# A change to a kernel

A Trainium2 kernel in Tile. Each change is traced through the code before it is run; then its result is given, and at the end why.

## The inputs

From the reference program:

~~~python
D_MODEL = 1024
BATCH = 1
SEQ = 1024
DEPTH = 1
D_MIX = D_MODEL
D_GM = D_MIX // 4
D_RG = D_MIX // 2
D_FT = D_MIX - D_GM - D_RG
GM_HEADS = 4
GM_HEAD_DIM = D_GM // GM_HEADS
GM_CHUNK = 128
RG_HEADS = 8
RG_HEAD_DIM = D_RG // RG_HEADS
RG_CONV = 4
RG_CONV_LEFT = 2
RG_C = 8.0
FT_GROUPS = 4
FT_GROUP_DIM = D_FT // FT_GROUPS
D_FF = 4 * D_MODEL
D_IN = 2 * D_GM + 2 * D_RG + D_FT
SPLITS = (D_GM, 2 * D_GM, 2 * D_GM + D_RG, 2 * D_GM + 2 * D_RG)
EPS = 1e-6
kernel_name = "hybrid_gmlp_rglru_fnet_encoder"
_drawn_inputs = setup_inputs
def setup_inputs(seed: int = 0) -> dict:
    key = jax.random.key(seed)
    ks = jax.random.split(key, 26)
    f32 = jnp.float32
    def nrm(k, shape, scale):
        return jax.random.normal(k, shape, f32) * scale
    def gain(k, shape):
        return 1.0 + 0.05 * jax.random.normal(k, shape, f32)
    u = jax.random.uniform(ks[17], (DEPTH, 2, RG_HEADS, RG_HEAD_DIM), f32, minval=0.9, maxval=0.999)
    a_base = u ** (1.0 / RG_C)
    rg_lam = jnp.log(a_base) - jnp.log1p(-a_base)
    return {
        "x": nrm(ks[0], (BATCH, SEQ, D_MODEL), 1.0),
        "c": nrm(ks[1], (BATCH, D_MODEL), 1.0),
        "w_ada": nrm(ks[2], (DEPTH, D_MODEL, 6 * D_MODEL), 0.5 * D_MODEL ** -0.5),
        "b_ada": nrm(ks[3], (DEPTH, 6 * D_MODEL), 0.01),
        "g_pre_mix": gain(ks[4], (DEPTH, D_MODEL)),
        "g_post_mix": gain(ks[5], (DEPTH, D_MODEL)),
        "w_in": nrm(ks[6], (DEPTH, D_MODEL, D_IN), D_MODEL ** -0.5),
        "gm_ln_g": gain(ks[7], (DEPTH, D_GM)),
        "gm_ln_b": nrm(ks[8], (DEPTH, D_GM), 0.01),
        "gm_w_s": nrm(ks[9], (DEPTH, GM_HEADS, GM_CHUNK, GM_CHUNK), GM_CHUNK ** -0.5),
        "gm_b_s": gain(ks[10], (DEPTH, GM_HEADS, GM_CHUNK)),
        "rg_conv_w": nrm(ks[11], (DEPTH, RG_CONV, D_RG), RG_CONV ** -0.5),
        "rg_conv_b": nrm(ks[12], (DEPTH, D_RG), 0.01),
        "rg_w_a": nrm(ks[13], (DEPTH, 2, RG_HEADS, RG_HEAD_DIM, RG_HEAD_DIM), RG_HEAD_DIM ** -0.5),
        "rg_b_a": nrm(ks[14], (DEPTH, 2, RG_HEADS, RG_HEAD_DIM), 0.01),
        "rg_w_x": nrm(ks[15], (DEPTH, 2, RG_HEADS, RG_HEAD_DIM, RG_HEAD_DIM), RG_HEAD_DIM ** -0.5),
        "rg_b_x": nrm(ks[16], (DEPTH, 2, RG_HEADS, RG_HEAD_DIM), 0.01),
        "rg_lam": rg_lam,
        "ft_w": nrm(ks[18], (DEPTH, FT_GROUPS, FT_GROUP_DIM, FT_GROUP_DIM), FT_GROUP_DIM ** -0.5),
        "ft_b": nrm(ks[19], (DEPTH, FT_GROUPS, FT_GROUP_DIM), 0.01),
        "g_mix_out": gain(ks[20], (DEPTH, D_MIX)),
        "w_out": nrm(ks[21], (DEPTH, D_MIX, D_MODEL), D_MIX ** -0.5),
        "g_pre_ff": gain(ks[22], (DEPTH, D_MODEL)),
        "g_post_ff": gain(ks[23], (DEPTH, D_MODEL)),
        "w_ff1": nrm(ks[24], (DEPTH, D_MODEL, D_FF), D_MODEL ** -0.5),
        "w_ff2": nrm(ks[25], (DEPTH, D_FF, D_MODEL), D_FF ** -0.5),
    }
def setup_inputs(seed=0):
    import zlib
    import numpy as np
    out = dict(_drawn_inputs(seed))
    spreads = {}
    factors = {'b_ada': 3.545,
     'g_pre_mix': 3.517,
     'g_post_mix': 3.531,
     'gm_ln_g': 33.548,
     'gm_ln_b': 64.0,
     'gm_b_s': 33.654,
     'rg_conv_b': 8.0,
     'rg_b_a': 64.0,
     'rg_b_x': 63.607,
     'ft_b': 39.466,
     'g_mix_out': 3.935,
     'g_pre_ff': 3.621,
     'g_post_ff': 3.984}
    for name, (base, spread) in spreads.items():
        noise = np.random.default_rng([zlib.crc32(name.encode()), seed]).standard_normal(out[name].shape)
        drawn = base * np.exp(spread * noise) if base else spread * noise
        out[name] = __import__('jax').numpy.asarray(drawn.astype(out[name].dtype))
    for name, factor in factors.items():
        out[name] = (out[name] * factor).astype(out[name].dtype)
    return out
~~~

## The kernel

This version passes the check below. Parts that the changes do not touch are left out, as marked.

~~~python
from contextlib import nullcontext
import concourse.bass as bass
import concourse.tile as tile
from concourse import mybir
from concourse._compat import with_exitstack
F32 = mybir.dt.float32
F32R = mybir.dt.float32r
AF = mybir.ActivationFunctionType
ALU = mybir.AluOpType
PSUM = bass.MemoryType.PSUM
MUL, ADD, SUB = ALU.mult, ALU.add, ALU.subtract
D = 1024
S = 1024
DFF = 4096
NK = 8
EPS = 1e-6
HALF = ((0, 512), (512, 1024))
PV = {}
_n = 0
for _name, _w in (("b_ada", 48), ("g_pre_mix", 8), ("g_post_mix", 8), ("g_pre_ff", 8), ("g_post_ff", 8),
                  ("g_mix_out", 8), ("conv_w", 16), ("conv_b", 4), ("b_a", 8), ("b_x", 8), ("lam", 8),
                  ("ft_b", 2), ("ln_g", 2), ("ln_b", 2)):
    PV[_name] = (_n, _w)
    _n += _w
NPV = _n
@with_exitstack
def trunk(ctx, tc, xT, c, pv, ident, w_ada, w_k, w_in, w_v, gates, k1, k2, k3, gmft, w_out, w_ff1, w_ff2, out):
    nc = tc.nc
    const = ctx.enter_context(tc.tile_pool(name="const", bufs=1))
    pool = ctx.enter_context(tc.tile_pool(name="pool", bufs=20))
    psum = ctx.enter_context(tc.tile_pool(name="psum", bufs=8, space=PSUM))
    dram = ctx.enter_context(tc.tile_pool(name="dram", bufs=1, space=bass.MemoryType.DRAM))
    V, A, G, T = nc.vector, nc.scalar, nc.gpsimd, nc.tensor
    def tt(name, dt=F32, n=1024):
        return pool.tile([128, n], dt, tag="t", name=name)
    def th(name, dt=F32, n=512):
        return pool.tile([128, n], dt, tag="h", name=name, bufs=7)
    def pb(name="pb"):
        return psum.tile([128, 512], F32, tag="b", name=name)
    def pa(name="pa"):
        return [pb(name), pb(name)]
    def act2(out, ps, func, **kw):
        for h, (a, b) in enumerate(HALF):
            A.activation(out=out[:, a:b], in_=ps[h], func=func, **kw)
    def ctile(name, n, dt=F32, bufs=1):
        return const.tile([128, n], dt, name=name, tag=name, bufs=bufs)
    pvt = ctile("pvt", NPV)
    idt = ctile("idt", 128)
    ones = ctile("ones", 128)
    eps = ctile("eps", 1)
    mod = ctile("mod", 48)
    ab = ctile("ab", 56)
    sp = ctile("sp", 64)
    HL = const.tile([128, 8, 2, 1024], F32R, name="HL", tag="HL")
    big = const.tile([128, 8, 1024], F32, name="big", tag="big")
    x1d = dram.tile([8, 128, 1024], F32, name="x1d", tag="x1d")
    a1, b1, a2, b2, g1, g2, bp1 = (ab[:, i * 8:i * 8 + 8] for i in range(7))
    def col(name, i, n=1):
        a = PV[name][0] + i
        return pvt[:, a:a + n]
    clock = [0.0]
    tasks = []
    busy = [False]
    class Task:
        def __init__(self, gen, delay):
            self.gen, self.at, self.done = gen, clock[0] + delay, False
            tasks.append(self)
        def step(self):
            busy[0] = True
            try:
                self.at = clock[0] + (next(self.gen) or 0.0)
            except StopIteration:
                self.done = True
                tasks.remove(self)
            busy[0] = False
    def spawn(gen, delay=0.0):
        return Task(gen, delay)
    def pump():
        if busy[0]:
            return
        n = 0
        while n < 64:
            due = [t for t in tasks if t.at <= clock[0]]
            if not due:
                return
            min(due, key=lambda t: t.at).step()
            n += 1
    def join(*ts):
        for t in ts:
            while not t.done:
                t.step()
    pe = [None]
    def behind():
        return tc.issue_after(pe[0]) if pe[0] is not None else nullcontext()
    def mm(o, w, x, start, stop, more=False):
        pe[0] = T.matmul(o, w, x, start=start, stop=stop, skip_group_check=more).ins
        n = 1
        for d in o.shape[1:]:
            n *= d
        clock[0] += n / 2400.0 * (4 if w.dtype == F32 else 1)
    def mm3(outs, wh, wl, xs, start, stop, more=False):
        n = len(outs)
        for i in range(n):
            mm(outs[i], wh, xs[i][0], start, False, more)
        for i in range(n):
            mm(outs[i], wh, xs[i][1], False, False, more)
        for i in range(n):
            mm(outs[i], wl, xs[i][0], False, stop, more)
        pump()
    def load(src, n=1024, name="raw", tag="r"):
        r = pool.tile([128, n], F32, tag=tag, name=name, bufs={"r": 4}.get(tag))
        nc.sync.dma_start(out=r, in_=src)
        return r
    def split(src, n=1024, hi=None, lo=None, eng=None):
        hi = tt("hi", F32R, n) if hi is None else hi
        lo = tt("lo", F32R, n) if lo is None else lo
        A.copy(hi, src)
        (eng or V).tensor_tensor(out=lo, in0=src, in1=hi, op=SUB)
        return hi, lo
    wlist = []
    for m in (0, 1, 4, 5):
        wlist.append((("in", m), w_in[m], G))
    for i in range(2):
        wlist.append((("v", i), w_v[i], G))
    for m in (6, 7):
        wlist.append((("in", m), w_in[m], G))
    KO = (6, 7, 0, 1, 2, 3, 4, 5)
    for k in KO:
        wlist.append((("out", k), w_out[k], G))
    for f in range(4):
        wlist.append((("1", f), w_ff1[f], V))
    for b in (0, 1):
        for f in (2 * b, 2 * b + 1):
            wlist.append((("2", f), w_ff2[f], V))
    for f in (30, 31):
        wlist.append((("2", f), w_ff2[f], V))
    windex = {key: i for i, (key, _, _) in enumerate(wlist)}
    wtile, wpos = {}, [0]
    def prep_to(i):
        while wpos[0] <= min(i, len(wlist) - 1):
            key, src, eng = wlist[wpos[0]]
            wtile[key] = split(load(src, tag="r"), eng=eng)
            wpos[0] += 1
    def want(key, ahead=2):
        prep_to(windex[key] + ahead)
        return wtile[key]
    def hx(k, a, b):
        return HL[:, k, 0, a:b], HL[:, k, 1, a:b]
    def rstd(ss, n, dst, w=512):
        c = w // 128
        with behind():
            for i in range(c):
                mm(dst[:, i:i + 1], ss[:, i * 128:(i + 1) * 128], ones[:, 0:1], True, True)
        sd = ctile("sd", 8, bufs=4)
        dg = ctile("dg", 512)
        A.activation(out=sd[:, 0:c], in_=dst[:, 0:c], func=AF.Sqrt, scale=1.0 / n, bias=eps)
        V.reciprocal(sd[:, 4:4 + c], sd[:, 0:c])
        V.tensor_tensor(out=dg[:, 0:w].rearrange("p (i j) -> p i j", i=c),
                        in0=idt.unsqueeze(1).to_broadcast([128, c, 128]),
                        in1=sd[:, 4:4 + c].unsqueeze(2).to_broadcast([128, c, 128]), op=MUL)
        yield 2.6
        with behind():
            mm(dst[:, 0:w], ones, dg[:, 0:w], True, True)
    def run(gen):
        for _ in gen:
            pass
    nc.sync.dma_start(out=pvt, in_=pv)
    cond = tt("cond")
    nc.sync.dma_start(out=cond, in_=c)
    G.memset(ones, 1.0)
    G.memset(eps, EPS)
    def load_x(hh, m):
        a, b = HALF[hh]
        nc.sync.dma_start(out=big[:, m:m + 2, a:b], in_=xT[m:m + 2, :, a:b].rearrange("m p s -> p m s"))
    for m in range(0, 8, 2):
        load_x(0, m)
        if m == 0:
            nc.sync.dma_start(out=idt, in_=ident)
    sg = tt("sg")
    A.activation(out=sg, in_=cond, func=AF.Tanh, scale=0.5)
    V.tensor_scalar(out=sg, in0=sg, scalar1=1.0, scalar2=0.5, op0=ADD, op1=MUL)
    V.tensor_tensor(out=cond, in0=cond, in1=sg, op=MUL)
    def xsum(hh, m, ss, eng):
        a, b = HALF[hh]
        for k in (m, m + 1):
            if k == 0:
                A.activation(out=ss, in_=big[:, k, a:b], func=AF.Square)
                continue
            sq = th("sq")
            A.activation(out=sq, in_=big[:, k, a:b], func=AF.Square)
            eng.tensor_tensor(out=ss, in0=ss, in1=sq, op=ADD)
    wr, ar, wka, wkb = {}, {}, {}, {}
    def stage_load(k):
        wr[k] = load(w_k[k], 768, "wkr", "r")
        ar[k] = (load(w_ada[8 + k], tag="t"), load(w_ada[k], tag="t"))
    def stage_mod(k):
        r1, r0 = ar.pop(k)
        G.tensor_tensor(out=r0, in0=r0, in1=cond, op=MUL)
        V.scalar_tensor_tensor(out=r1, in0=r1, scalar=1.0, in1=cond, op0=MUL, op1=MUL,
                               accum_out=mod[:, 8 + k:9 + k])
        V.scalar_tensor_tensor(out=a1[:, k:k + 1], in0=mod[:, 8 + k:9 + k], scalar=bp1[:, k:k + 1],
                               in1=col("g_pre_mix", k), op0=ADD, op1=MUL)
        raw = wr.pop(k)
        if k % 2 == 0:
            wka[k // 2] = tt("wka", F32R)
        wa, wb = wka[k // 2], tt("wkb", F32R)
        o = (k % 2) * 512
        split(raw[:, 0:256], 256, wa[:, o:o + 256], wa[:, o + 256:o + 512])
        split(raw[:, 256:768], 512, wb[:, 0:512], wb[:, 512:1024])
        wkb[k] = wb
        A.activation(out=r0, in_=r0, func=AF.Copy, accum_out=mod[:, k:k + 1])
        V.tensor_scalar(out=b1[:, k:k + 1], in0=mod[:, k:k + 1], scalar1=col("b_ada", k), scalar2=None, op0=ADD)
    def stage_h(k, hh, rx):
        a, b = HALF[hh]
        xk = big[:, k, a:b]
        V.scalar_tensor_tensor(out=xk, in0=xk, scalar=a1[:, k:k + 1], in1=rx[hh], op0=MUL, op1=MUL)
        A.activation(out=HL[:, k, 0, a:b], in_=xk, func=AF.Identity, bias=b1[:, k:k + 1])
        V.scalar_tensor_tensor(out=HL[:, k, 1, a:b], in0=xk, scalar=b1[:, k:k + 1], in1=HL[:, k, 0, a:b],
                               op0=ADD, op1=SUB)
    def kw(k, m):
        if m < 2:
            o = (k % 2) * 512 + m * 128
            return wka[k // 2][:, o:o + 128], wka[k // 2][:, o + 256:o + 384]
        o = (m - 2) * 128
        return wkb[k][:, o:o + 128], wkb[k][:, o + 512:o + 640]
    def stage_mm(k, hh, ps, ms):
        for m in ms:
            mm3([ps[m]], *kw(k, m), [hx(k, *HALF[hh])], k == 0, k == 7)
    rx = pa("rx")
    ss0 = th("ss")
    for m in range(0, 8, 2):
        xsum(0, m, ss0, V)
    stage_load(0)
    stage_load(1)
    V.tensor_scalar(out=bp1, in0=col("b_ada", 8, 8), scalar1=1.0, scalar2=None, op0=ADD)
    run(rstd(ss0, D, rx[0]))
    stage_mod(0)
    stage_h(0, 0, rx)
    stage_load(2)
    stage_mod(1)
    ss1 = th("ss")
    ps = [pb("zk%d" % i) for i in range(6)]
    def evac_z(m, ps, hh, eng):
        a, b = HALF[hh]
        src = ps[m]
        if eng is A:
            A.copy(big[:, 2 + m, a:b], src)
        else:
            V.tensor_copy(big[:, 2 + m, a:b], src)
    for k in range(8):
        stage_mm(k, 0, ps, range(6))
# ... lines 252 to 261 left out
        if k == 6:
            run(rstd(ss1, D, rx[1]))
    def consts():
        lam = col("lam", 0, 8)
        V.tensor_scalar(out=s0, in0=lam, scalar1=-1.0, scalar2=None, op0=MUL)
        V.tensor_tensor(out=s1, in0=lam, in1=s0, op=ALU.max)
        A.activation(out=s2, in_=s1, func=AF.Exp, scale=-1.0)
        V.tensor_scalar(out=s1, in0=s2, scalar1=2.0, scalar2=None, op0=ADD)
        V.reciprocal(s1, s1)
        V.tensor_tensor(out=s1, in0=s1, in1=s2, op=MUL)
        V.tensor_tensor(out=s2, in0=s1, in1=s1, op=MUL)
        V.tensor_scalar(out=s3, in0=s2, scalar1=2.0 / 19, scalar2=2.0 / 17, op0=MUL, op1=ADD)
        for q in (15, 13, 11, 9, 7, 5, 3, 1):
            V.tensor_tensor(out=s3, in0=s3, in1=s2, op=MUL)
            V.tensor_scalar(out=s3, in0=s3, scalar1=2.0 / q, scalar2=None, op0=ADD)
        V.tensor_tensor(out=s3, in0=s3, in1=s1, op=MUL)
        V.tensor_scalar(out=s0, in0=s0, scalar1=0.0, scalar2=None, op0=ALU.max)
        V.tensor_tensor(out=s3, in0=s3, in1=s0, op=ADD)
        V.tensor_scalar(out=m4, in0=s3, scalar1=-4.0, scalar2=None, op0=MUL)
        V.tensor_scalar(out=p2, in0=s3, scalar1=2.0, scalar2=None, op0=MUL)
        V.tensor_scalar(out=bah, in0=col("b_a", 0, 8), scalar1=0.5, scalar2=None, op0=MUL)
        V.tensor_scalar(out=bxh, in0=col("b_x", 0, 8), scalar1=0.5, scalar2=None, op0=MUL)
# ... lines 284 to 301 left out
    def ada(blk):
        r = load(w_ada[blk], tag="r")
        V.scalar_tensor_tensor(out=r, in0=r, scalar=1.0, in1=cond, op0=MUL, op1=MUL,
                               accum_out=mod[:, blk:blk + 1])
    def vec(dst, blk, gname, one):
        V.tensor_tensor(out=dst, in0=mod[:, blk:blk + 8], in1=col("b_ada", blk, 8), op=ADD)
        if one:
            V.tensor_scalar(out=dst, in0=dst, scalar1=1.0, scalar2=None, op0=ADD)
        if gname:
            V.tensor_tensor(out=dst, in0=dst, in1=col(gname, 0, 8), op=MUL)
    def ada_all():
        for blk in range(16, 48):
            ada(blk)
            yield 2.6
        vec(g1, 16, "g_post_mix", False)
        vec(b2, 24, None, False)
        vec(a2, 32, "g_pre_ff", True)
        vec(g2, 40, "g_post_ff", False)
    def z_mm(m, halves=(0, 1), p=None, ahead=2):
        wh, wl = want(("in", m), ahead)
        p = pa("z") if p is None else p
        for k in range(8):
            cs = slice(k * 128, k * 128 + 128)
            mm3([p[h] for h in halves], wh[:, cs], wl[:, cs],
                [hx(k, *HALF[h]) for h in halves], k == 0, k == 7)
        return p
    xr_t, xs_t = {}, {}
    def conv(t):
        z = big[:, 2 + t, :]
        xr = tt("xr")
        V.tensor_scalar(out=xr, in0=z, scalar1=col("conv_w", 8 + t), scalar2=col("conv_b", t), op0=MUL, op1=ADD)
        for k, (o0, o1, i0, i1) in ((0, (2, 1024, 0, 1022)), (1, (1, 1024, 0, 1023)), (3, (0, 1023, 1, 1024))):
            V.scalar_tensor_tensor(out=xr[:, o0:o1], in0=z[:, i0:i1], scalar=col("conv_w", k * 4 + t),
                                   in1=xr[:, o0:o1], op0=MUL, op1=ADD)
            yield 0.9
        xr_t[t] = xr
        xs_t[t] = split(xr)
    gs_t = {}
    def gate_w(t):
        gr = load(gates[t], 512, "graw")
        gs = tt("gs", F32R)
        split(gr, 512, gs[:, 0:512], gs[:, 512:1024])
        gs_t[t] = gs
    def rg(t):
        gs = gs_t.pop(t)
        xh, xl = xs_t.pop(t)
# ... lines 348 to 387 left out
        G.tensor_tensor(out=st[0][1], in0=st[0][1], in1=st[1][1], op=ADD)
# ... lines 389 to 405 left out
    def ysplit(k, hh):
        a, b = HALF[hh]
        split(big[:, k, a:b], 512, HL[:, k, 0, a:b], HL[:, k, 1, a:b])
# ... lines 409 to 425 left out
    def ft_fold(t):
        z = big[:, 6 + t, :]
        P = tt("pq")
        G.tensor_copy(P[:, 0:513:512], z[:, 0:513:512])
        G.tensor_tensor(out=P[:, 1:512], in0=z[:, 1:512], in1=z[:, 1023:512:-1], op=ADD)
        G.tensor_tensor(out=P[:, 513:1024], in0=z[:, 1:512], in1=z[:, 1023:512:-1], op=SUB)
        q = P[:, 512:1024]
        F = tt("fo")
        G.tensor_tensor(out=F[:, 0:256], in0=P[:, 0:256], in1=P[:, 512:256:-1], op=ADD)
        G.tensor_tensor(out=F[:, 256:512], in0=P[:, 0:256], in1=P[:, 512:256:-1], op=SUB)
        G.memset(F[:, 512:513], 0.0)
        G.tensor_tensor(out=F[:, 513:768], in0=q[:, 1:256], in1=q[:, 511:256:-1], op=SUB)
        G.tensor_tensor(out=F[:, 768:1023], in0=q[:, 1:256], in1=q[:, 511:256:-1], op=ADD)
# ... lines 439 to 443 left out
    def ft_g():
        gt = th("ftg")
        p = pb("gp")
        for t in range(2):
            for i in range(2):
                o = (t * 2 + i) * 128
                mm(p[:, o:o + 128], kt[2][:, 514 + i * 128:642 + i * 128], gm[:, 768 + t * 128:896 + t * 128],
                   True, True)
        A.copy(gt, p)
        return gt
    def ft_a(t, F, ex, gt):
        p = pa("fa")
        for j in range(8):
            o = (t * 2 + j // 4) * 128
            mm(p[j // 4][:, (j % 4) * 128:(j % 4) * 128 + 128], F[:, j * 128:j * 128 + 128], gt[:, o:o + 128], True, True)
            pump()
        q = pb("fx")
        mm(q[:, 0:128], ex, gt[:, t * 256:t * 256 + 128], True, True)
        at, ax = tt("at"), th("ax", F32, 128)
        act2(at, p, AF.Copy)
        A.copy(ax, q[:, 0:128])
        return at, ax
# ... lines 466 to 473 left out
        for dst, pairs in ((Es, ((ba[4], sinE[0]), (ba[5], sinE[1]))),
                           (Ec, ((ba[0], cosE[0]), (ba[1], cosE[1]), (ax, cosE[2]))),
                           (Os, ((ba[6], sinO[0]), (ba[7], sinO[1]))),
                           (Oc, ((ba[2], cosO[0]), (ba[3], cosO[1])))):
# ... lines 478 to 486 left out
        V.scalar_tensor_tensor(out=y[:, 0:513:2], in0=Ec, scalar=b, in1=Es, op0=ADD, op1=SUB)
        V.scalar_tensor_tensor(out=y[:, 514:1024:2], in0=Ec[:, 255:0:-1], scalar=b, in1=Es[:, 255:0:-1], op0=ADD, op1=ADD)
        V.scalar_tensor_tensor(out=y[:, 1:512:2], in0=Oc, scalar=b, in1=Os, op0=ADD, op1=SUB)
        V.scalar_tensor_tensor(out=y[:, 513:1024:2], in0=Oc[:, ::-1], scalar=b, in1=Os[:, ::-1], op0=ADD, op1=ADD)
    def rg_all():
        for t in range(4):
            if t + 1 < 4:
                gate_w(t + 1)
                nxt = conv(t + 1)
            else:
                nxt = iter(())
            for w in rg(t):
                yield w
                next(nxt, None)
            for w in nxt:
                yield w
# ... lines 503 to 519 left out
    F = [ft_fold(t) for t in range(2)]
    for t in range(1):
        act2(big[:, t, :], z_mm(t, ahead=1), AF.Copy)
    FA = [ft_a(t, *F[t], gt) for t in range(2)]
# ... lines 524 to 535 left out
        A.activation(out=big[:, t, :], in_=big[:, t, :], func=AF.Gelu_apprx_tanh)
    for t in range(2):
        A.activation(out=graw[t], in_=graw[t], func=AF.Gelu_apprx_tanh)
        V.tensor_tensor(out=big[:, 2 + t, :], in0=big[:, 2 + t, :], in1=graw[t], op=MUL)
# ... lines 540 to 546 left out
    def vchunk(n):
        return vs[n // 4][:, (n % 4) * 256:(n % 4) * 256 + 256]
    def lnorm():
        for n in range(8):
            V.bn_stats(out=st6[:, n * 6:n * 6 + 6], in_=vchunk(n))
            V.bn_aggr(out=mv[:, n * 2:n * 2 + 2], in_=st6[:, n * 6:n * 6 + 6])
        mv3 = mv.rearrange("p (n k) -> p n k", k=2)
        A.activation(out=rsv[:, 0:8], in_=mv3[:, :, 1], func=AF.Sqrt, bias=eps)
        yield 0.1
        V.reciprocal(rsv[:, 0:8], rsv[:, 0:8])
        V.scalar_tensor_tensor(out=rsv[:, 8:16], in0=mv3[:, :, 0], scalar=-1.0, in1=rsv[:, 0:8], op0=MUL, op1=MUL)
        for n in range(8):
            V.tensor_scalar(out=vchunk(n), in0=vchunk(n), scalar1=rsv[:, n:n + 1], scalar2=rsv[:, 8 + n:9 + n],
                            op0=MUL, op1=ADD)
            yield 0.4
    tln = spawn(lnorm(), 0.0)
    pump()
    tgf = [spawn(norm_group((6, 7), 256), 1.0)]
    def smix():
        tg = th("tg", F32, 256)
        p = pb("rw")
        for h in range(4):
            q = (h % 2) * 64
            mm(p[q:q + 64, (h // 2) * 128:(h // 2) * 128 + 128], ones[:, 0:64], wsT[:, h * 128:h * 128 + 128],
               True, True)
        for t in range(2):
            cs = slice(t * 128, t * 128 + 128)
            V.scalar_tensor_tensor(out=tg[:, cs], in0=p[:, cs], scalar=col("ln_b", t), in1=bsb[:, cs],
                                   op0=MUL, op1=ADD)
        out = []
        for t in range(2):
            p = pa("sp")
            for n in range(8):
                for h in (2 * t, 2 * t + 1):
                    q = (h % 2) * 64
                    mm(p[n // 4][q:q + 64, (n % 4) * 128:(n % 4) * 128 + 128], vchunk(n)[:, h * 64:h * 64 + 64],
                       wsT[:, h * 128:h * 128 + 128], True, True)
                pump()
            s = tt("sg")
            for h, (a, b) in enumerate(HALF):
                V.scalar_tensor_tensor(out=s[:, a:b].rearrange("p (n q) -> p n q", n=4),
                                       in0=p[h].rearrange("p (n q) -> p n q", n=4), scalar=col("ln_g", t),
                                       in1=tg[:, t * 128:t * 128 + 128].unsqueeze(1).to_broadcast([128, 4, 128]),
                                       op0=MUL, op1=ADD)
            out.append(s)
        return out
    def gate(t, p, halves):
        a, b = HALF[halves[0]][0], HALF[halves[-1]][1]
        g = th("gg", F32, b - a)
        for h in halves:
            A.activation(out=g[:, HALF[h][0] - a:HALF[h][1] - a], in_=p[h], func=AF.Gelu_apprx_tanh)
        y = big[:, 2 + t, a:b]
        V.tensor_tensor(out=y, in0=y, in1=g, op=MUL)
    pz = [pa("z"), pa("z")]
    for t in range(2):
        z_mm(6 + t, (0,), pz[t])
        gate(2 + t, pz[t], (0,))
    join(tln)
    sgt = smix()
    for t in range(2):
        V.tensor_tensor(out=big[:, t, :], in0=big[:, t, :], in1=sgt[t], op=MUL)
    tgf.append(spawn(norm_group((0, 1), 256), 2.0))
    def norm_rg(hh):
        a, b = HALF[hh]
        s = th("gss")
        for j, k in enumerate((2, 3, 4, 5)):
            if j == 0:
                A.activation(out=s, in_=big[:, k, a:b], func=AF.Square)
            else:
                q = th("gsq")
                A.activation(out=q, in_=big[:, k, a:b], func=AF.Square)
                V.tensor_tensor(out=s, in0=s, in1=q, op=ADD)
        yield 2.6
        rp = pb("grs")
        yield from rstd(s, 512, rp)
        for k in (2, 3, 4, 5):
            yk = big[:, k, a:b]
            V.scalar_tensor_tensor(out=yk, in0=yk, scalar=col("g_mix_out", k), in1=rp, op0=MUL, op1=MUL)
            ysplit(k, hh)
    tn0 = spawn(norm_rg(0), 0.6)
    for t in range(2):
        z_mm(6 + t, (1,), pz[t])
        gate(2 + t, pz[t], (1,))
    join(*tgf)
    for k in KO[0:4]:
        ysplit(k, 0)
    for k in KO[0:4]:
        ysplit(k, 1)
    tn1 = spawn(norm_rg(1), 0.6)
    osum = {}
    def o_evac(m, hh, p):
        a, b = HALF[hh]
        A.copy(big[:, m, a:b], p)
        if m == 0:
            osum[hh] = th("os")
            A.activation(out=osum[hh], in_=p, func=AF.Square)
        else:
            q = th("oq")
            A.activation(out=q, in_=p, func=AF.Square)
            V.tensor_tensor(out=osum[hh], in0=osum[hh], in1=q, op=ADD)
    def proj(hh, outer, late):
        a, b = HALF[hh]
        n = 4 if outer else 0
        ps = [pb("op%d" % i) for i in range(n)]
        for j, k in enumerate(KO if outer else ()):
            if j == 4:
                join(*late)
            wh, wl = want(("out", k))
            for m in range(n):
                cs = slice(m * 128, m * 128 + 128)
                mm3([ps[m]], wh[:, cs], wl[:, cs], [hx(k, a, b)], j == 0, j == 7)
        for m in range(n):
            o_evac(m, hh, ps[m])
        for m in range(n, 8):
            q = pb("op")
            cs = slice(m * 128, m * 128 + 128)
            for j, k in enumerate(KO):
                wh, wl = wtile["out", k]
                mm3([q], wh[:, cs], wl[:, cs], [hx(k, a, b)], j == 0, j == 7)
            o_evac(m, hh, q)
    def load_half(src, m, hh):
        a, b = HALF[hh]
        xh = pool.tile([128, 512], F32, tag="y", name="xh", bufs=6)
        nc.sync.dma_start(out=xh, in_=src[m][:, a:b])
        return xh
    def resid(hh):
        a, b = HALF[hh]
        r1 = pb("r1")
        yield from rstd(osum[hh], D, r1)
        s = th("xs")
        for m in range(8):
            o = big[:, m, a:b]
            V.scalar_tensor_tensor(out=o, in0=o, scalar=g1[:, m:m + 1], in1=r1, op0=MUL, op1=MUL)
            V.tensor_tensor(out=o, in0=o, in1=load_half(xT, m, hh), op=ADD)
            nc.scalar.dma_start(out=x1d[m][:, a:b], in_=o)
            if m == 0:
                A.activation(out=s, in_=o, func=AF.Square)
            else:
                q = th("xq")
                A.activation(out=q, in_=o, func=AF.Square)
                V.tensor_tensor(out=s, in0=s, in1=q, op=ADD)
            yield 2.1
        yield 2.0
        r2 = pb("r2")
        yield from rstd(s, D, r2)
        for m in range(8):
            o = big[:, m, a:b]
            u = th("u2")
            V.scalar_tensor_tensor(out=u, in0=o, scalar=a2[:, m:m + 1], in1=r2, op0=MUL, op1=MUL)
            A.activation(out=HL[:, m, 0, a:b], in_=u, func=AF.Identity, bias=b2[:, m:m + 1])
            V.scalar_tensor_tensor(out=HL[:, m, 1, a:b], in0=u, scalar=b2[:, m:m + 1], in1=HL[:, m, 0, a:b],
                                   op0=ADD, op1=SUB)
            yield 1.2
    proj(0, True, (tn0,))
    join(tn1, tad)
    tr0 = spawn(resid(0), 0.5)
    proj(1, False, ())
    join(tr0)
    ft = {}
    def ff1(f, halves, ahead=2):
        wh, wl = want(("1", f), ahead)
        p = {h: pb("f1") for h in halves}
        a, b = HALF[halves[0]][0], HALF[halves[-1]][1]
        if len(halves) == 2:
            hi, lo = tt("fh", F32R), tt("fl", F32R)
            for h in halves:
                ft[f, h] = (hi[:, HALF[h][0]:HALF[h][1]], lo[:, HALF[h][0]:HALF[h][1]])
            ft[f] = (hi, lo)
        else:
            hl = tt("fhl", F32R)
            hi, lo = ft[f, halves[0]] = hl[:, 0:512], hl[:, 512:1024]
        for k in range(8):
            cs = slice(k * 128, k * 128 + 128)
            mm3([p[h] for h in halves], wh[:, cs], wl[:, cs],
                [hx(k, *HALF[h]) for h in halves], k == 0, k == 7)
        r = tt("fr", F32, b - a)
        for h in halves:
            A.activation(out=r[:, HALF[h][0] - a:HALF[h][1] - a], in_=p[h], func=AF.Relu)
        A.activation(out=hi, in_=r, func=AF.Square)
        V.tensor_tensor(out=r, in0=r, in1=r, op=MUL)
        V.tensor_tensor(out=lo, in0=r, in1=hi, op=SUB)
    def ff2(b, halves, first, ahead=2):
        fs = (2 * b, 2 * b + 1)
        ws = [want(("2", f), ahead) for f in fs]
        for m in range(8):
            p = {h: pb("f2") for h in halves}
            cs = slice(m * 128, m * 128 + 128)
            for j, f in enumerate(fs):
                mm3([p[h] for h in halves], ws[j][0][:, cs], ws[j][1][:, cs],
                    [ft[f, h] for h in halves], j == 0, j == 1)
            for h in halves:
                acc = big[:, m, HALF[h][0]:HALF[h][1]]
                if first:
                    V.tensor_copy(acc, p[h])
                else:
                    V.tensor_tensor(out=acc, in0=acc, in1=p[h], op=ADD)
    order = [None]
    def hlsplit(raw, eng, name):
        t = tt(name, F32R)
        with tc.issue_after(order[0]) if order[0] is not None else nullcontext():
            order[0] = A.copy(t[:, 0:512], raw).ins
        eng.tensor_tensor(out=t[:, 512:1024], in0=raw, in1=t[:, 0:512], op=SUB)
        return t[:, 0:512], t[:, 512:1024]
    def comb(x, y, op, eng, name):
        t = th(name)
        eng.tensor_tensor(out=t, in0=x, in1=y, op=op)
        return t
    hT = {}
    def h_comb(p):
        def raw(k, h):
            t = th("hr")
            a, b = HALF[h]
            G.tensor_tensor(out=t, in0=HL[:, k, 0, a:b], in1=HL[:, k, 1, a:b], op=ADD)
            return t
        b11, b12 = raw(p, 0), raw(p, 1)
        T1 = comb(b12, b11, SUB, V, "hT")
# ... lines 763 to 769 left out
        hT["M6", p] = hlsplit(T2, V, "hc")
        dst = HL[:, p, 0, 512:1024], HL[:, p, 1, 512:1024]
        A.copy(dst[0], T4)
        V.tensor_tensor(out=dst[1], in0=T4, in1=dst[0], op=SUB)
        hT["M4", p] = dst
        hT["M1", p] = hx(p, 0, 512)
        hT["M2", p] = hx(4 + p, 0, 512)
        hT["M3", p] = hx(4 + p, 512, 1024)
    O1 = ("M1", "M2", "M6", "M5", "M7", "M4", "M3")
    O2 = ("M2", "M1", "M4", "M5", "M7", "M3", "M6")
    class FF1:
        def __init__(self, b):
            self.b, self.S, self.W = b, {}, {}
        def load(self):
            b = self.b
            wa, wb = (load(w_ff1[f]) for f in (2 * b, 2 * b + 1))
            self.a = wa[:, 0:512], wa[:, 512:1024], wb[:, 0:512], wb[:, 512:1024]
        def prep(self, i):
            a11, a12, a21, a22 = self.a
            S, q = self.S, O1[i]
            if q == "M6":
                S[1] = comb(a21, a22, ADD, G, "S1")
                S[2] = comb(S[1], a11, SUB, G, "S2")
            raw = {"M1": lambda: a11, "M2": lambda: a12, "M4": lambda: a22, "M5": lambda: S[1],
                   "M6": lambda: S[2], "M7": lambda: comb(a11, a21, SUB, G, "S3"),
                   "M3": lambda: comb(a12, S[2], SUB, V, "S4")}[q]()
            self.W[q] = hlsplit(raw, G, "wc")
        def step(self, i):
            q = O1[i]
            if i == 0:
                self.y = [pool.tile([128, 512], F32, tag="y", name="y", bufs=6) for _ in range(4)]
            c11, c12, c21, c22 = self.y
            first = q != "M2"
            if first:
                self.p = pb("f1")
                if q == "M5":
                    self.p5 = self.p
            p = self.p
            wh, wl = self.W.pop(q)
            for k in range(4):
                cs = slice(k * 128, k * 128 + 128)
                mm3([p], wh[:, cs], wl[:, cs], [hT[q, k]], first and k == 0, k == 3, not first)
            if q == "M1":
                A.copy(c21, p)
            elif q == "M2":
                A.activation(out=c11, in_=p, func=AF.Relu)
                A.activation(out=c11, in_=c11, func=AF.Square)
            elif q == "M6":
                V.tensor_tensor(out=c21, in0=c21, in1=p, op=ADD)
            elif q == "M5":
                V.tensor_tensor(out=c12, in0=c21, in1=p, op=ADD)
            elif q == "M7":
                V.tensor_tensor(out=c21, in0=c21, in1=p, op=ADD)
                V.tensor_tensor(out=c22, in0=c21, in1=self.p5, op=ADD)
            elif q == "M4":
                V.tensor_tensor(out=c21, in0=c21, in1=p, op=SUB)
                self.act(c21)
            else:
                V.tensor_tensor(out=c12, in0=c12, in1=p, op=ADD)
                self.act(c12)
                self.act(c22)
                ya_t[self.b] = self.y
        def act(self, c):
            A.activation(out=c, in_=c, func=AF.Relu)
            A.activation(out=c, in_=c, func=AF.Square)
    class FF2:
        def __init__(self, b):
            self.b, self.S, self.W, self.X = b, {}, {}, {}
        def load(self):
            b = self.b
            ra, rb = (load(w_ff2[f]) for f in (2 * b, 2 * b + 1))
            self.a = ra[:, 0:512], rb[:, 0:512], ra[:, 512:1024], rb[:, 512:1024]
        def prep(self, i):
            a11, a12, a21, a22 = self.a
            S, q = self.S, O2[i]
            if q == "M5":
                S[1] = comb(a21, a22, ADD, G, "S1")
            if q == "M3":
                S[2] = comb(S[1], a11, SUB, G, "S2")
            raw = {"M1": lambda: a11, "M2": lambda: a12, "M4": lambda: a22, "M5": lambda: S[1],
                   "M6": lambda: S[2], "M7": lambda: comb(a11, a21, SUB, G, "S3"),
                   "M3": lambda: comb(S[2], a12, SUB, V, "S4")}[q]()
            self.W[q] = hlsplit(raw, G, "wc")
        def xprep(self, i):
            b11, b12, b21, b22 = ya_t[self.b]
            S, q = self.S, O2[i]
            if q == "M4":
                S["T1"] = comb(b12, b11, SUB, V, "T1")
                S["T2"] = comb(b22, S["T1"], SUB, V, "T2")
            raw = {"M1": lambda: b11, "M2": lambda: b21, "M3": lambda: b22, "M5": lambda: S["T1"],
                   "M6": lambda: S["T2"], "M4": lambda: comb(S["T2"], b21, SUB, V, "T4"),
                   "M7": lambda: comb(b22, b12, SUB, V, "T3")}[q]()
            self.X[q] = hlsplit(raw, V, "xc")
        def step(self, i):
            q = O2[i]
            first = q not in ("M1", "M5", "M3")
            if first:
                self.p = [pb("f2") for _ in range(4)]
            ps = self.p
            wh, wl = self.W.pop(q)
            x = self.X.pop(q)
            for m in range(4):
                cs = slice(m * 128, m * 128 + 128)
                mm3([ps[m]], wh[:, cs], wl[:, cs], [x], first, True, not first)
            for m in range(4):
                acc, op = {"M2": (big[:, 4 + m, 0:512], SUB), "M1": (big[:, m, 0:512], ADD),
                           "M4": (big[:, 4 + m, 0:512], SUB), "M5": (big[:, 4 + m, 512:1024], ADD),
                           "M7": (big[:, 4 + m, 0:512], ADD), "M3": (big[:, m, 512:1024], ADD),
                           "M6": (big[:, 4 + m, 0:512], ADD)}[q]
                V.tensor_tensor(out=acc, in0=acc, in1=ps[m], op=op)
    ya_t = {}
    def last(b, lo, hi):
        fs = (2 * b, 2 * b + 1)
        ws = [want(("2", f)) for f in fs]
        n = hi - lo
        sm = th("fs", F32, n)
        for m in range(8):
            p = pb("f3")[:, 0:n]
            cs = slice(m * 128, m * 128 + 128)
            for j, f in enumerate(fs):
                mm3([p], ws[j][0][:, cs], ws[j][1][:, cs], [(ft[f][0][:, lo:hi], ft[f][1][:, lo:hi])], j == 0, j == 1)
            acc = big[:, m, lo:hi]
            V.tensor_tensor(out=acc, in0=acc, in1=p, op=ADD)
            if m == 0:
                A.activation(out=sm, in_=acc, func=AF.Square)
            else:
                q = th("fq", F32, n)
                A.activation(out=q, in_=acc, func=AF.Square)
                V.tensor_tensor(out=sm, in0=sm, in1=q, op=ADD)
        return sm
    def finish(sm, lo, hi):
        n = hi - lo
        xin = []
        for m in range(0, 8, 2):
            xh = tt("xh", F32, 2 * n).rearrange("p (m s) -> p m s", m=2)
            nc.sync.dma_start(out=xh, in_=x1d[m:m + 2, :, lo:hi].rearrange("m p s -> p m s"))
            xin.append(xh)
        r = pb("r3")
        yield from rstd(sm, D, r, n)
        for m in range(8):
            o = big[:, m, lo:hi]
            V.scalar_tensor_tensor(out=o, in0=o, scalar=g2[:, m:m + 1], in1=r[:, 0:n], op0=MUL, op1=MUL)
            (G if m % 3 == 1 else V).tensor_tensor(out=o, in0=o, in1=xin[m // 2][:, m % 2, :], op=ADD)
            if m % 2 == 1:
                nc.sync.dma_start(out=out[m - 1:m + 1, :, lo:hi].rearrange("m p s -> p m s"),
                                  in_=big[:, m - 1:m + 1, lo:hi])
            yield 0.9
    tr1 = spawn(resid(1), 0.5)
    for f in range(4):
        ff1(f, (0,), min(2, 3 - f))
    ff2(0, (0,), True, 1)
    ff2(1, (0,), False, 0)
    join(tr1)
    def h_all():
        for p in range(4):
            h_comb(p)
            yield 4.0
    B0 = 2
    b1s = {b: FF1(b) for b in range(B0, 16)}
    b2s = {b: FF2(b) for b in range(B0, 15)}
    b1s[B0].load()
    for f in range(4):
        ff1(f, (1,))
    th_ = spawn(h_all(), 0.0)
    ff2(0, (1,), True)
    ff2(1, (1,), False)
    join(th_)
    for m in range(4):
        V.tensor_tensor(out=big[:, m, 512:1024], in0=big[:, 4 + m, 512:1024], in1=big[:, m, 512:1024], op=SUB)
        V.tensor_tensor(out=big[:, 4 + m, 512:1024], in0=big[:, 4 + m, 512:1024], in1=big[:, 4 + m, 0:512], op=SUB)
        V.tensor_tensor(out=big[:, 4 + m, 0:512], in0=big[:, 4 + m, 0:512], in1=big[:, m, 0:512], op=SUB)
    OFF, LEAD, XLEAD, LOAD = 3.0, 4.0, 3.0, 8.0
    ev = []
    for b in range(B0, 16):
        t0 = 14.0 * (b - B0)
        if b > B0:
            ev.append((t0 - LOAD, b1s[b].load, ()))
        for i in range(7):
            ev.append((t0 + 2 * i - LEAD, b1s[b].prep, (i,)))
            ev.append((t0 + 2 * i, b1s[b].step, (i,)))
        if b < 15:
            t0 += 14.0 + OFF
            ev.append((t0 - LOAD, b2s[b].load, ()))
            for i in range(7):
                ev.append((t0 + 2 * i - LEAD, b2s[b].prep, (i,)))
                ev.append((t0 + 2 * i - XLEAD, b2s[b].xprep, (i,)))
                ev.append((t0 + 2 * i, b2s[b].step, (i,)))
    for _, fn, args in sorted(ev, key=lambda e: e[0]):
        fn(*args)
    for j, f in enumerate((30, 31)):
        hi, lo = tt("fh", F32R), tt("fl", F32R)
        for h, (a, b) in enumerate(HALF):
            split(ya_t[15][2 * j + h], 512, hi[:, a:b], lo[:, a:b])
        ft[f] = (hi, lo)
    for m in range(4):
        V.tensor_tensor(out=big[:, 4 + m, 0:512], in0=big[:, 4 + m, 0:512], in1=big[:, m, 0:512], op=ADD)
    for m in range(4):
        G.tensor_tensor(out=big[:, 4 + m, 512:1024], in0=big[:, 4 + m, 512:1024], in1=big[:, 4 + m, 0:512], op=ADD)
        G.tensor_tensor(out=big[:, m, 512:1024], in0=big[:, 4 + m, 512:1024], in1=big[:, m, 512:1024], op=SUB)
    tf = None
    for lo, hi in ((0, 512), (512, 768), (768, 1024)):
        sm = last(15, lo, hi)
        if tf is not None:
            join(tf)
        tf = spawn(finish(sm, lo, hi), 0.6)
    join(tf)
def _layout(inp):
    import numpy as np
    f = lambda n: np.asarray(inp[n])
    cols = lambda v: v.reshape(-1, 128).T
    dt = f("x").dtype
    pv = np.concatenate([
        cols(f("b_ada")[0]), cols(f("g_pre_mix")[0]), cols(f("g_post_mix")[0]), cols(f("g_pre_ff")[0]),
        cols(f("g_post_ff")[0]), cols(f("g_mix_out")[0]), cols(f("rg_conv_w")[0].reshape(-1)),
        cols(f("rg_conv_b")[0]), cols(f("rg_b_a")[0].reshape(-1)), cols(f("rg_b_x")[0].reshape(-1)),
        cols(f("rg_lam")[0].reshape(-1)), cols(f("ft_b")[0].reshape(-1)), cols(f("gm_ln_g")[0]),
        cols(f("gm_ln_b")[0])], axis=1)
    w_in = f("w_in")[0]
    wi = w_in.reshape(8, 128, 14, 128).transpose(2, 1, 0, 3).reshape(14, 128, 1024)[:8]
    wv = w_in[:, 256:512].reshape(2, 4, 128, 256).transpose(0, 2, 1, 3).reshape(2, 128, 1024)
    gates = np.zeros((4, 128, 2, 2, 128), dt)
    for j, n in enumerate(("rg_w_a", "rg_w_x")):
        w = f(n)[0].reshape(2, 4, 2, 64, 64)
        for e in range(2):
            gates[:, e * 64:e * 64 + 64, :, j, e * 64:e * 64 + 64] = w[:, :, e].transpose(1, 2, 0, 3)
    gates = gates.reshape(4, 128, 512)
    ftw = np.zeros((128, 2, 128), dt)
    w = f("ft_w")[0].reshape(2, 2, 64, 64)
    for e in range(2):
        ftw[e * 64:e * 64 + 64, :, e * 64:e * 64 + 64] = w[:, e].transpose(1, 0, 2)
    bs = np.repeat(f("gm_b_s")[0].reshape(2, 2, 1, 128), 64, axis=2).reshape(2, 128, 128).transpose(1, 0, 2)
    gmft = np.concatenate([f("gm_w_s")[0].transpose(2, 0, 1).reshape(128, 512), bs.reshape(128, 256),
                           ftw.reshape(128, 256)], axis=1)
    tw = 2 * np.pi / S
    t = np.arange(128)[:, None]
    p = np.arange(257)[None, :]
    o = 2 * np.arange(256)[None, :] + 1
    c2 = np.zeros((128, 257))
    c2[0] = 1.0 - 2.0 * (np.arange(257) % 2)
    k1 = np.concatenate([np.cos(tw * (2 * p * t % S)), np.cos(tw * (2 * p * (t + 128) % S)), c2], axis=1)
    u = np.arange(64)
    ang = 2 * np.pi * (u[:, None] * u[None, :] % 64) / 64
    ch = np.zeros((128, 2, 128))
    for e in range(2):
        ch[e * 64:e * 64 + 64, 0, e * 64:e * 64 + 64] = np.cos(ang) / 256
        ch[e * 64:e * 64 + 64, 1, e * 64:e * 64 + 64] = np.sin(ang) / 256
    k2 = np.concatenate([np.sin(tw * (2 * p * t % S)), np.sin(tw * (2 * p * (t + 128) % S)), ch.reshape(128, 256)], axis=1)
    k3 = np.concatenate([np.cos(tw * (o * t % S)), np.cos(tw * (o * (t + 128) % S)),
                         np.sin(tw * (o * (t + 1) % S)), np.sin(tw * (o * (t + 129) % S))], axis=1)
    f32 = np.float32
    return {
        "xT": f("x")[0].T.reshape(8, 128, 1024),
        "c": np.broadcast_to(f("c")[0], (128, 1024)),
        "pv": pv,
        "ident": np.eye(128, dtype=f32),
        "w_ada": f("w_ada")[0].T.reshape(48, 128, 1024),
        "w_k": w_in[:, 1024:].reshape(8, 128, 768),
        "w_in": wi,
        "w_v": wv,
        "gates": gates,
        "k1": k1.astype(f32), "k2": k2.astype(f32), "k3": k3.astype(f32),
        "gmft": gmft,
        "w_out": f("w_out")[0].reshape(8, 128, 1024),
        "w_ff1": f("w_ff1")[0].reshape(8, 128, 32, 128).transpose(2, 1, 0, 3).reshape(32, 128, 1024),
        "w_ff2": f("w_ff2")[0].reshape(32, 128, 1024),
    }
def kernel(**inputs):
# ... lines 1037 to 1041 left out
    for name, a in _layout(inputs).items():
        a = np.ascontiguousarray(a)
        arrays[f"in_{name}_dram"] = a
        args.append(nc.dram_tensor(f"in_{name}_dram", a.shape, mybir.dt.from_np(a.dtype), kind="ExternalInput").ap())
    args.append(nc.dram_tensor("out_0_dram", (8, 128, 1024), F32, kind="ExternalOutput").ap())
    with tile.TileContext(nc) as tc:
        trunk(tc, *args)
    r = run_bass_kernel_spmd(nc, [arrays], core_ids=[0])
    o = r.results[0]["out_0_dram"].reshape(1024, 1024)
    return np.ascontiguousarray(o.T)[None]
~~~

## The check

Each version is built for the chip and then run in the instruction-level simulator with its race detector on. The run must end, and the outputs must be finite and agree with the reference within bounds. A version can fail by a data race, a semaphore race, a deadlock, NaN or inf, wrong values, a read of memory that it has not written, or a refusal by the build. The simulator fills memory that was never written with NaN and refuses most reads of bytes that still belong to an earlier tile. Tile gives a tile its slot at its first write; tiles of one tag take their slots in the order in which the code first writes them, while other ready work may be reordered; a deadlock over slots is found when the kernel is built. The race detector takes semaphore waits and drains, with what follows from them, as order. Queue order serves between TensorE's matmuls and transposes, except in the row-tile case below; on another engine it does not order a compute instruction's write after an earlier compute instruction's read, whatever the distance. It also counts as data races, when nothing orders them, two engines on one PSUM bank and 32-partition quadrant, reads included; two matmuls from different row tiles of one tiling mode into one bank and quadrant; and two Pool instructions in which different Q7 cores both read or both write the same 16 partitions, the cores being counted from each operand's start partition. A wait on an engine's compute instruction covers its earlier compute instructions. Most reads of SBUF or PSUM bytes last written under another tensor's name are refused, padding included.

## Change 1, to the kernel above

~~~diff
--- before.py
+++ after.py
@@ -34,7 +34,7 @@
     def tt(name, dt=F32, n=1024):
         return pool.tile([128, n], dt, tag="t", name=name)
     def th(name, dt=F32, n=512):
-        return pool.tile([128, n], dt, tag="h", name=name, bufs=7)
+        return pool.tile([128, n], dt, tag="h", name=name, bufs=8)
     def pb(name="pb"):
         return psum.tile([128, 512], F32, tag="b", name=name)
     def pa(name="pa"):
@@ -148,9 +148,11 @@
         return HL[:, k, 0, a:b], HL[:, k, 1, a:b]
     def rstd(ss, n, dst, w=512):
         c = w // 128
+        ss = ss if isinstance(ss, list) else [ss]
         with behind():
             for i in range(c):
-                mm(dst[:, i:i + 1], ss[:, i * 128:(i + 1) * 128], ones[:, 0:1], True, True)
+                for j, t in enumerate(ss):
+                    mm(dst[:, i:i + 1], t[:, i * 128:(i + 1) * 128], ones[:, 0:1], j == 0, j == len(ss) - 1)
         sd = ctile("sd", 8, bufs=4)
         dg = ctile("dg", 512)
         A.activation(out=sd[:, 0:c], in_=dst[:, 0:c], func=AF.Sqrt, scale=1.0 / n, bias=eps)
@@ -666,7 +668,7 @@
             o_evac(m, hh, q)
     def load_half(src, m, hh):
         a, b = HALF[hh]
-        xh = pool.tile([128, 512], F32, tag="y", name="xh", bufs=6)
+        xh = pool.tile([128, 512], F32, tag="y", name="xh", bufs=5)
         nc.sync.dma_start(out=xh, in_=src[m][:, a:b])
         return xh
     def resid(hh):
@@ -797,7 +799,7 @@
         def step(self, i):
             q = O1[i]
             if i == 0:
-                self.y = [pool.tile([128, 512], F32, tag="y", name="y", bufs=6) for _ in range(4)]
+                self.y = [pool.tile([128, 512], F32, tag="y", name="y", bufs=5) for _ in range(4)]
             c11, c12, c21, c22 = self.y
             first = q != "M2"
             if first:
@@ -882,7 +884,7 @@
         fs = (2 * b, 2 * b + 1)
         ws = [want(("2", f)) for f in fs]
         n = hi - lo
-        sm = th("fs", F32, n)
+        sm = [th("fs", F32, n) for _ in range(2)]
         for m in range(8):
             p = pb("f3")[:, 0:n]
             cs = slice(m * 128, m * 128 + 128)
@@ -890,30 +892,72 @@
                 mm3([p], ws[j][0][:, cs], ws[j][1][:, cs], [(ft[f][0][:, lo:hi], ft[f][1][:, lo:hi])], j == 0, j == 1)
             acc = big[:, m, lo:hi]
             V.tensor_tensor(out=acc, in0=acc, in1=p, op=ADD)
-            if m == 0:
-                A.activation(out=sm, in_=acc, func=AF.Square)
+            if m < 2:
+                A.activation(out=sm[m], in_=acc, func=AF.Square)
             else:
                 q = th("fq", F32, n)
                 A.activation(out=q, in_=acc, func=AF.Square)
-                V.tensor_tensor(out=sm, in0=sm, in1=q, op=ADD)
+                (G if m % 2 else V).tensor_tensor(out=sm[m % 2], in0=sm[m % 2], in1=q, op=ADD)
         return sm
+    def load_x1(lo, hi):
+        n = hi - lo
+        g = 1024 // n
+        xin = []
+        for m in range(0, 8, g):
+            xh = tt("xh", F32, g * n).rearrange("p (m s) -> p m s", m=g)
+            nc.sync.dma_start(out=xh, in_=x1d[m:m + g, :, lo:hi].rearrange("m p s -> p m s"))
+            xin += [xh[:, i, :] for i in range(g)]
+        return xin
     def finish(sm, lo, hi):
         n = hi - lo
-        xin = []
-        for m in range(0, 8, 2):
-            xh = tt("xh", F32, 2 * n).rearrange("p (m s) -> p m s", m=2)
-            nc.sync.dma_start(out=xh, in_=x1d[m:m + 2, :, lo:hi].rearrange("m p s -> p m s"))
-            xin.append(xh)
+        xin = load_x1(lo, hi)
         r = pb("r3")
         yield from rstd(sm, D, r, n)
         for m in range(8):
             o = big[:, m, lo:hi]
             V.scalar_tensor_tensor(out=o, in0=o, scalar=g2[:, m:m + 1], in1=r[:, 0:n], op0=MUL, op1=MUL)
-            (G if m % 3 == 1 else V).tensor_tensor(out=o, in0=o, in1=xin[m // 2][:, m % 2, :], op=ADD)
+            G.tensor_tensor(out=o, in0=o, in1=xin[m], op=ADD)
             if m % 2 == 1:
                 nc.sync.dma_start(out=out[m - 1:m + 1, :, lo:hi].rearrange("m p s -> p m s"),
                                   in_=big[:, m - 1:m + 1, lo:hi])
             yield 0.9
+    def last128(b, lo, hi):
+        fs = (2 * b, 2 * b + 1)
+        ws = [want(("2", f)) for f in fs]
+        xh = tt("xh").rearrange("p (m s) -> p m s", m=8)
+        nc.sync.dma_start(out=xh, in_=x1d[:, :, lo:hi].rearrange("m p s -> p m s"))
+        r = pb("r4")
+        sq, og = [], []
+        for g in range(2):
+            p = pb("f4")
+            for i in range(4):
+                cs = slice((g * 4 + i) * 128, (g * 4 + i) * 128 + 128)
+                for j, f in enumerate(fs):
+                    mm3([p[:, i * 128:i * 128 + 128]], ws[j][0][:, cs], ws[j][1][:, cs],
+                        [(ft[f][0][:, lo:hi], ft[f][1][:, lo:hi])], j == 0, j == 1)
+            acc = big[:, 4 * g:4 * g + 4, lo:hi]
+            V.tensor_tensor(out=acc, in0=acc, in1=p.rearrange("p (m s) -> p m s", m=4), op=ADD)
+            q = th("fq")
+            A.activation(out=q.rearrange("p (m s) -> p m s", m=4), in_=acc, func=AF.Square)
+            sq += [q[:, i * 128:i * 128 + 128] for i in range(4)]
+        for m in range(8):
+            A.activation(out=big[:, m, lo:hi], in_=big[:, m, lo:hi], func=AF.Copy, scale=g2[:, m:m + 1])
+        with behind():
+            for i, q in enumerate(sq):
+                mm(r[:, 0:1], q, ones[:, 0:1], i == 0, i == 7)
+        sd = ctile("sd", 8, bufs=4)
+        dg = ctile("dg", 512)
+        A.activation(out=sd[:, 0:1], in_=r[:, 0:1], func=AF.Sqrt, scale=1.0 / D, bias=eps)
+        V.reciprocal(sd[:, 4:5], sd[:, 0:1])
+        V.tensor_scalar(out=dg[:, 0:128], in0=idt, scalar1=sd[:, 4:5], scalar2=None, op0=MUL)
+        yield 0.5
+        with behind():
+            mm(r[:, 0:128], ones, dg[:, 0:128], True, True)
+        for g in range(2):
+            acc = big[:, 4 * g:4 * g + 4, lo:hi]
+            V.tensor_tensor(out=acc, in0=acc, in1=r[:, 0:128].unsqueeze(1).to_broadcast([128, 4, 128]), op=MUL)
+            V.tensor_tensor(out=acc, in0=acc, in1=xh[:, 4 * g:4 * g + 4, :], op=ADD)
+            nc.sync.dma_start(out=out[4 * g:4 * g + 4, :, lo:hi].rearrange("m p s -> p m s"), in_=acc)
     tr1 = spawn(resid(1), 0.5)
     for f in range(4):
         ff1(f, (0,), min(2, 3 - f))
@@ -966,13 +1010,12 @@
     for m in range(4):
         G.tensor_tensor(out=big[:, 4 + m, 512:1024], in0=big[:, 4 + m, 512:1024], in1=big[:, 4 + m, 0:512], op=ADD)
         G.tensor_tensor(out=big[:, m, 512:1024], in0=big[:, 4 + m, 512:1024], in1=big[:, m, 512:1024], op=SUB)
-    tf = None
-    for lo, hi in ((0, 512), (512, 768), (768, 1024)):
-        sm = last(15, lo, hi)
-        if tf is not None:
-            join(tf)
-        tf = spawn(finish(sm, lo, hi), 0.6)
-    join(tf)
+    sm = last(15, 0, 512)
+    tf = spawn(finish(sm, 0, 512), 3.0)
+    sm = last(15, 512, 896)
+    tg = spawn(finish(sm, 512, 896), 2.4)
+    run(last128(15, 896, 1024))
+    join(tf, tg)
 def _layout(inp):
     import numpy as np
     f = lambda n: np.asarray(inp[n])
~~~

### Trace

1. Hunks in order.
- `th`: tag "h" goes from 7 to 8 slots of 2 KiB.
- `rstd`: accepts a list; the column sums accumulate over its members.
- `load_half` and `FF1.step`: tag "y" goes from 6 to 5 slots of 2 KiB, so SBUF stays level.
- `last`: two sum tiles, odd adds on Pool.
- `load_x1`: loads `x1d` into "t" tiles. `finish` uses it, and its adds all go to Pool.
- `last128`: new tail for 128 columns. It uses "t", two "h" tiles, PSUM tag "b", and tags "sd" (4 slots) and "dg" (1 slot).
- Driver: ranges 0:512, 512:896 and 896:1024. `tf` and `tg` are both live, and `last128` goes through `run`.

2. Can five "y" slots stall the FF loop? Take FF1(b) at t0.
- Its tiles are first written in the order c21, c11, c12, c22.
- FF1(b+1) writes c21' at t0+14 (fifth slot), c11' at t0+16, c12' at t0+20 and c22' at t0+22.
- In FF2(b), xprep(i) is at t0+14+2i. xprep(2) at t0+18 is the last reader of b11 (T1) and b21 (T4). b12 is last read in xprep(4) at t0+22, which was appended to `ev` before FF1(b+1)'s step(4), so the stable sort puts it first.
- So c11' must wait for readers that stand later in the code. Does xprep(2) need anything from c11'? T1, T2 and T4 are Vector ops on older y tiles. Their "h" slots wait only on earlier combs, and S2 is the only long holder. The M2 matmuls finish without c11', and the "wc" tiles are freed by TensorE.
- `order[0]` chains only the `A.copy` calls, not the Relu. The Relu can be passed by ready work, so there is no cycle. The last block, b=15, has the same pattern.

3. `rstd` with a list: for each i, j=0 starts and j=1 stops in one column. Each column's group closes before the next opens. A plain tile is wrapped to a list of one, so older callers are unchanged. All these matmuls use full rows, so there is no row-tile conflict.

4. `load_x1` shapes:
- n=512 gives g=2 and 1024-wide tiles.
- n=384 gives g=1024//384=2 and 768-wide tiles, m=0,2,4,6, so `xin` has 8 entries.
- `rstd` with w=384 has c=3 and uses `sd[:, 4:7]`, which fits in 8 columns.

5. `last`: sm[0] and sm[1] are written at m=0 and m=1 before any add. The Pool add is all SBUF, so it is legal. "h" tiles held at the end number at most 2+2+2, within 8.

6. `last128` PSUM: each "f4" bank gets four 128-column groups, each with start at j=0 and stop at j=1. They run one after another, so clearing the bits does not break a closed sum. The row sum accumulates 8 matmuls into `r[:, 0:1]`. The later `mm(r[:, 0:128], ...)` overwrites it after the Sqrt has read it, an order Tile tracks.

7. Now tag "dg", `ctile("dg", 512)` with one slot. Each `rstd` writes dg, yields 2.6, and only afterwards emits its reader `mm(dst[:, 0:w], ones, dg[:, 0:w], ...)`. Formerly `join(tf)` stood before each new spawn. Now two can overlap, so the clock must be run.
- `last(15, 512, 896)`: 8 × 2 × 3 matmuls of 384/2400 = 7.68. `tf` is due at 3.0: it writes dg_tf, and its reader comes at about 5.6, still inside this `last`. dg_tf is therefore finished with.
- `tg` is spawned with delay 2.4.
- `last128`: each `mm3` is 3 × 128/2400 = 0.16, with F32R weights and so factor 1. After the first, 0.16; after the eighth, 1.28; after the sixteenth, 2.56, plus whatever `tf` steps add.

8. Does `tg` really take its first step there? `run` does not set `busy`, so each `mm3` ends in a live `pump()`. The fifteenth lands on about 2.40, which rounding may tip either way. The sixteenth, at 2.56, is past 2.4 without doubt. So tg's first step is traced before the loop of `last128` ends: the loads, the column sums, the Sqrt, then the write of dg_tg. It next falls due 2.6 later.

9. What follows in `last128`: the `AF.Copy` scalings, eight 1-column `mm` calls (plain `mm`, no pump), then `dg = ctile("dg", 512)` written by `V.tensor_scalar(out=dg[:, 0:128], ...)`. This is dg_128, the next tile of that tag. Its slot is free only when dg_tg is released, that is, after all accessors of dg_tg. One of them, tg's second matmul, has not been traced.
- The `yield 0.5` is ignored by `run`, so no task steps. Then `with behind(): mm(r[:, 0:128], ones, dg[:, 0:128], ...)` makes this matmul `pe[0]`.

10. `join(tf, tg)`: `tf` has only its m loop left, with no TensorE work. Then tg resumes with `with behind(): mm(dst[:, 0:w], ones, dg...)`. `behind()` is `tc.issue_after(pe[0])`, so tg's matmul must issue after the matmul of `last128`.

11. Could reordering rescue it, tg's matmul going first? The edge of step 10 forbids that. The chain is:
- dg_128 write waits for the release of dg_tg;
- that release waits for tg's second matmul;
- that matmul must follow `last128`'s matmul;
- and that one reads dg_128.

Tile gives the slot in first-write order, dg_tg before dg_128, so this is a closed cycle.

12. Remaining places. "sd" has 4 slots, enough here. The `AF.Copy` with a pointer scale is in SBUF and adds no bias. Output DMAs read `big` after its writes, as tracked. The left-out parts of `norm_group` do not bear on the tail.

13. Weighing: the "y" reduction only delays. The "dg" cycle rests on fixed clock sums (2.56 against 2.4), one slot and an explicit edge, so it holds on every schedule and is met while the build schedules the kernel. The forecast is a deadlock over slots at build.

Verdict before the run: it deadlocks (chance of passing: 5 in 100).

### Result

The version deadlocked.

~~~text
DeadlockException: Deadlock detected!
Tile dg_8258 (needed by I-8261, InstTensorScalarPtr from kernel.py::952) is waiting for a slot of tag 'dg' (without tag= or offset=, a tile's tag is its name) of pool 'const' (bufs=1); all of that tag's slots are held by dg_8234.
If the tiles on a line above must be live at the same time, raise bufs= for their tag or give some of them another tag.
  line 1090, in kernel: with tile.TileContext(nc) as tc:
~~~

## Trying a fix

Steps 7 to 11 of the trace found it. Tile dg_8258, written by I-8261, is the diagonal of `last128`. dg_8234, holding the only slot (bufs=1), is that of `tg`, whose second matmul is traced after and behind the one reading dg_8258. A repair needs separate storage for the tail's 128 columns.

~~~diff
--- before.py
+++ after.py
@@ -947,5 +947,5 @@
                 mm(r[:, 0:1], q, ones[:, 0:1], i == 0, i == 7)
         sd = ctile("sd", 8, bufs=4)
-        dg = ctile("dg", 512)
+        dg = th("dg", F32, 128)
         A.activation(out=sd[:, 0:1], in_=r[:, 0:1], func=AF.Sqrt, scale=1.0 / D, bias=eps)
         V.reciprocal(sd[:, 4:5], sd[:, 0:1])
~~~

The tail's diagonal now takes one of the eight "h" slots, so it no longer waits for `tg`. Sum and square tiles in "h" have their last readers traced before this write, so no new cycle forms. SBUF stays the same size, whereas a second 2 KiB "dg" slot might not fit. Up to 17 of 20 "t" slots are in use and PSUM needs few banks. The remaining risk is a race or wrong value in the new tail, which has never been run. Chance of passing: 87 in 100.

The patched version passed the check.

The run confirms that a separate tile removes the deadlock and that five "y" slots and the rewritten tail pass together; the patched version was not run on a chip. The patch cures the fault and gives up no overlap or part of the change. Separate storage is not the only repair, though: stepping `tg` past its second matmul before `last128` writes its diagonal would also break the cycle, but would give up that part of the overlap. That a second 2 KiB "dg" slot might not fit stays untested. `tf` and `tg` still share the one "dg" slot. With these delays the reader of the diagonal of `tf` is traced before `tg` writes its own, so changed delays would need another look.

## Why change 1 failed

The order of first writes, from the text of the check, gives the slot to the diagonal of `tg` first, and the edge from `behind()` in the code puts the matmul that would release it after the one of `last128`. Neither can then go first. Before the change, `join(tf)` stood ahead of each new spawn, so in the tail each diagonal's reader was traced before the next diagonal was written.

On a chip. The build stops while the instructions are being ordered, so no program exists and nothing reaches a chip.

The trace in hindsight. The forecast was right. Steps 7 to 11 decided it: 2.56 against 2.4, the single slot, and the edge from `behind()`.

Step 7, "its reader comes at about 5.6", is false. `tf` first steps at the seventh `mm3` (7 × 0.48 = 3.36), so it is next due at 5.96 and runs after the thirteenth, at about 6.25. That is still inside `last`, so nothing changes.

Step 2, "S2 is the only long holder", is false. T2 is written in `xprep(2)` and read in `xprep(6)`, eight units, as long as S2 of FF1.

The patched version keeps five "y" slots, which settles that doubt for the build and simulator. It also keeps the list sums and the eight "h" slots.

To carry over. When a change lets two generator tasks overlap that a join kept apart, check each tag that has too few slots for both and is written before a yield and read after it, and whether an issue-after edge places that reader behind an instruction needing the same slot.
